# A change to a kernel

A Trainium2 kernel in raw Bass. Each change is traced through the code before it is run; then its result is given, and at the end why.

## The inputs

From the reference program:

~~~python
D_MODEL = 1024
BATCH = 1
SEQ = 512
DEPTH = 4
N_MIXERS = 3
EPS = 1e-6
N_GLA = (DEPTH + 2) // 3
N_SGU = (DEPTH + 1) // 3
N_FOX = DEPTH // 3
GLA_HEADS = 4
GLA_DK = D_MODEL // (2 * GLA_HEADS)
GLA_DV = D_MODEL // GLA_HEADS
GLA_KD = GLA_HEADS * GLA_DK
GLA_VD = GLA_HEADS * GLA_DV
GLA_RANK = 16
GLA_NORMALIZER = 16.0
GLA_CHUNK = 64
GLA_IN = 2 * GLA_KD + 2 * GLA_VD + GLA_RANK
SGU_WIDTH = D_MODEL
SGU_GROUPS = 4
SGU_GDIM = SGU_WIDTH // SGU_GROUPS
SGU_CHUNK = 128
SGU_IN = 3 * SGU_WIDTH
FOX_HEADS = 16
FOX_DH = 64
FOX_AD = FOX_HEADS * FOX_DH
FOX_BLOCK = 128
FOX_IN = 4 * FOX_AD + FOX_HEADS
FORGET_BIAS_INIT = 2.0
DEPTH_2 = 2
N_MIXERS_2 = 2
NEG_INF = -1e30
MIX_WIDTH = D_MODEL
TOK_WIDTH = 3 * MIX_WIDTH // 4
MEM_WIDTH = MIX_WIDTH // 4
DILATED_GROUPS = ((128, 1), (512, 4), (2048, 16))
ATT_HEAD_DIM = 64
ATT_HEADS = TOK_WIDTH // ATT_HEAD_DIM
HEADS_PER_GROUP = ATT_HEADS // len(DILATED_GROUPS)
BAND_BLOCK = 64
REL_BUCKETS = 32
REL_MAX_DIST = 1024
def setup_inputs(seed=0):
    out = dict(first_inputs(seed))
    for name, value in second_inputs(seed + 1).items():
        if name != "x":
            out[name + "_2"] = value
    return out
def setup_inputs(seed=0):
    import zlib
    import numpy as np
    out = dict(_drawn_inputs(seed))
    spreads = {}
    factors = {'fox_b_f': 75.176, 'dn_out_norm_2': 19.72, 'fox_g_q': 3.718, 'fox_g_k': 3.915}
    for name, (base, spread) in spreads.items():
        noise = np.random.default_rng([zlib.crc32(name.encode()), seed]).standard_normal(out[name].shape)
        drawn = base * np.exp(spread * noise) if base else spread * noise
        out[name] = jnp.asarray(drawn.astype(out[name].dtype))
    for name, factor in factors.items():
        out[name] = (out[name] * factor).astype(out[name].dtype)
    return out
~~~

## The kernel

This version passes the check below. Parts that the changes do not touch are left out, as marked.

~~~python
import itertools
from contextlib import ExitStack
import concourse.bass as bass
from concourse import mybir
F32 = mybir.dt.float32
F32R = mybir.dt.float32r
I8 = mybir.dt.int8
BF16 = mybir.dt.bfloat16
ALU = mybir.AluOpType
ACT = mybir.ActivationFunctionType
AX = mybir.AxisListType.X
P = 128
S = 512
TT = S // P
# ... lines 15 to 24 left out
LEVELS = [1, 2, 4, 8, 16, 32, 64]
SG, SGD = 4, 256
FH, FD = 16, 64
# ... lines 28 to 31 left out
MH, MD, ML = 4, 64, 256
# ... lines 33 to 41 left out
def program(nc, io, out):
    ctx = ExitStack()
    with ctx:
        def sb(name, shape, dt=F32):
            return ctx.enter_context(nc.sbuf_tensor(name, shape, dt))
        def sem(name):
            return ctx.enter_context(nc.semaphore(name))
        def sig(prefix, names):
            return Group(**{n: sem(f"{prefix}_{n}") for n in names.split()})
        PS = ctx.enter_context(nc.psum_tensor("PS", [P, 8, 512], F32))
        x = sb("x", [P, TT, D])
        with nc.sbuf_tensor("hT_a", [P, KT, S], F32) as hT_a, nc.sbuf_tensor("hT_b", [P, KT, S], F32) as hT_b:
# ... lines 54 to 56 left out
        with nc.sbuf_tensor("w_raw", [P, NS, CK, BW], F32) as w_raw:
# ... lines 58 to 73 left out
        hf = tmp[:].rearrange("p (a s) -> p a s", a=2)
# ... lines 75 to 149 left out
        def act_feed(upto):
            for n in range(fed.act, min(upto + 1, len(chunks))):
# ... lines 152 to 155 left out
                nc.scalar.activation(w_hi[:, n % NS, :, 0:m], w_raw[:, n % NS, :, 0:m], ACT.Copy).then_inc(w_hidone, 1)
# ... lines 157 to 319 left out
        def act_bands():
            nc.scalar.wait_ge(vecT_done, 2)
            nc.scalar.activation(band.rows[:], PS[0:AHG, 4:7, :], ACT.Copy).then_inc(band_rows, 1)
# ... lines 323 to 341 left out
        def region(stack, **shapes):
            e = ExitStack()
            made = {n: e.enter_context(nc.sbuf_tensor(f"{stack}_{n}", v[0], v[1] if len(v) > 1 else F32))
                    for n, v in shapes.items()}
            e.close()
            return Group(**made)
# ... lines 348 to 350 left out
        first_mod = [start.mod[:, 0:2, :], start.mod[:, 2:4, :]] + \
                    [z[:].rearrange("p (a k) s -> p a (k s)", a=2) for z in (hT_a, hT_b)]
# ... lines 353 to 456 left out
        def pre_act_cols(q, scale, nt, place):
            for k in range(KT):
# ... lines 459 to 462 left out
                nc.scalar.activation(hf[:, k % 2, 0:nt * P], place(k), ACT.Identity, scale=scale[:, k:k + 1],
                                     bias=0.0).then_inc(q.pre.hf, 1)
# ... lines 465 to 469 left out
        def pre_dve_cols(q, a_hi, a_lo, nt):
            for k in range(KT):
                nc.vector.wait_ge(q.pre.hf, q.kb + k + 1)
                then_dve(nc.vector.tensor_copy(a_hi[:, k, :], hf[:, k % 2, 0:nt * P]))
                nc.vector.tensor_tensor(a_lo[:, k, :], hf[:, k % 2, 0:nt * P], a_hi[:, k, :].bitcast(F32),
# ... lines 475 to 712 left out
        def gla_layer(i, j):
# ... lines 714 to 762 left out
            def pe():
                pe_ = nc.tensor
                def part(b, forms, c):
# ... lines 766 to 775 left out
                part(K, k_forms, 0)
# ... lines 777 to 780 left out
                for c in range(1, K.n):
                    part(K, k_forms, c)
# ... lines 783 to 864 left out
            def act():
# ... lines 866 to 868 left out
                a.activation(r.v[:, :, 0:BW], PS[:, 0:4, :], ACT.Copy).then_inc(ps_evac, 1)
                act_feed(ahead(Q))
                a.wait_ge(w_used, Q.last + 1)
                a.activation(r.qT[:], PS[:, 4:8, :], ACT.Copy, scale=float(GDK) ** -0.5).then_inc(ps_evac, 1)
# ... lines 873 to 883 left out
                a.activation(r.kT[:], PS[:, 0:4, :], ACT.Copy).then_inc(ps_evac, 1)
                act_feed(ahead(K) + 1)
                def take(u):
# ... lines 887 to 889 left out
                    if b is V1:
                        ins = a.activation(r.v[:, n, BW:2 * BW], src, ACT.Copy)
# ... lines 892 to 900 left out
                for h, g in heads:
                    for l in range(NE):
# ... lines 903 to 913 left out
                        if l == 1:
# ... lines 915 to 917 left out
                            a.activation(r.KXT[:].rearrange("p t s -> p (t s)"), PS[:, 2, :], ACT.Copy).then_inc(q.kxs, 1)
# ... lines 919 to 966 left out
            def dve():
# ... lines 968 to 1009 left out
                for h, g in heads:
                    def copy_level(l):
                        c = NE * g + l
                        v.wait_ge(*((q.pe_e, c + 1) if l else (q.dg, g + 1)))
                        mask = ident[:].bitcast(mybir.dt.int32) if l == 0 else lvl[:, l - 1, :]
# ... lines 1015 to 1018 left out
                        v.copy_predicated(r.AT[:], mask.unsqueeze(1).to_broadcast([P, TT, P]),
# ... lines 1020 to 1070 left out
        def sgu_layer(i, j):
# ... lines 1072 to 1100 left out
            def pe():
# ... lines 1102 to 1107 left out
                def part(b, c0, c1):
# ... lines 1109 to 1119 left out
                part(U0, 0, 2)
# ... lines 1121 to 1125 left out
                part(U0, 2, 4)
                t_.wait_ge(ps_evac, U0.ev)
                part(Z0, 0, 2)
                t_.wait_ge(q.wsTd, 1)
                t_.matmul(PS[:, 5, :], ones[:], r.wsT[:].rearrange("p g t -> p (g t)"), start=True, stop=True).then_inc(q.wsT, 1)
                part(Z0, 2, 4)
# ... lines 1132 to 1159 left out
            def pool():
                def mask():
# ... lines 1162 to 1164 left out
                pool_mod(i + 1, after_two=mask)
            def dve():
                v = nc.vector
                def mixed(k):
                    v.wait_ge(q.mix, k + 1)
                    m = PS[:, 4 + (k + 2) % 4, :].rearrange("p (c t) -> p c t", c=TT)
                    h = hf[:, k % 2, :]
                    then_dve(v.scalar_tensor_tensor(out=h.rearrange("p (c t) -> p c t", c=TT), in0=m, scalar=vcol("sgu_g", k, 1),
                                                    in1=r.cst[:, k:k + 1, :].to_broadcast([P, TT, P]), op0=ALU.mult, op1=ALU.add))
                    v.tensor_tensor(r.usT[:, k, :], r.usT[:, k, :], h, ALU.mult).then_inc(q.gated, 1)
# ... lines 1175 to 1206 left out
                for k in range(4):
                    mixed(k)
# ... lines 1209 to 1214 left out
                for k in range(4, KT):
                    mixed(k)
# ... lines 1217 to 1270 left out
        def fox_layer(i, j):
# ... lines 1272 to 1278 left out
            r = region(f"fox{j}", qT=([P, KT, S],), kT=([P, KT, S],), v=([P, TT, D],), szT=([P, KT, S],),
                       FR=([P, 4, S],), cm=([P, P],),
                       mask=([P, P], BF16), unit=([P, P], BF16), sums=([P, 4 * FH],), gains=([P, 8],),
# ... lines 1282 to 1301 left out
            units = [(2 * pair + e2, t) for pair in range(NP) for t in range(TT) for e2 in range(2)]
# ... lines 1303 to 1327 left out
            def pe():
# ... lines 1329 to 1339 left out
                def scores(u):
# ... lines 1341 to 1349 left out
                    for u2 in (u, u + 1):
                        t_.matmul(PS[:, u2 % 3, t * P:n], r.unit[:], r.mask[:], start=False, stop=True).then_inc(q.sc, 1)
# ... lines 1352 to 1383 left out
            def act():
                a = nc.scalar
                for n, b in zip(kinds, wb):
# ... lines 1387 to 1389 left out
                    if n < 4:
                        a.activation((r.qT, r.kT)[n // 2][:, 4 * (n % 2):4 * (n % 2) + 4, :], src, ACT.Copy).then_inc(ps_evac, 1)
                    elif n < 6:
                        a.activation(r.v[:, :, (n - 4) * BW:(n - 3) * BW], src, ACT.Copy).then_inc(ps_evac, 1)
# ... lines 1394 to 1404 left out
                def evac(u):
# ... lines 1406 to 1409 left out
                    a.activation(PT[:, u % 2, 0:(t + 1) * P], PS[:, 3 + u % 2, 0:(t + 1) * P], ACT.Copy).then_inc(q.pts, 1)
# ... lines 1411 to 1429 left out
            def dve():
# ... lines 1431 to 1449 left out
                v.tensor_copy(r.mask[:], r.cm[:]).then_inc(q.cmb, 1)
# ... lines 1451 to 1459 left out
                def gate(k):
                    v.wait_ge(q.pv, 2 * TT * (k + 1))
                    then_dve(v.tensor_tensor(hf[:, k % 2, :], PS[:, 5 + k % 2, :], r.szT[:, k, :], ALU.mult))
                    then_dve(v.tensor_copy(hT_hi[:, k, :], hf[:, k % 2, :]))
                    v.tensor_tensor(hT_lo[:, k, :], hf[:, k % 2, :], hT_hi[:, k, :].bitcast(F32), ALU.subtract).then_inc(q.os, 1)
# ... lines 1465 to 1481 left out
        mem_x = sig("mem", "landed sd xnd tr hf split")
# ... lines 1483 to 1495 left out
        def softmax_units(units, u0, s0, p0, buf):
# ... lines 1497 to 1538 left out
            def act(out_view, between=None):
                a = nc.scalar
                def evac(w):
# ... lines 1542 to 1544 left out
                    a.activation(PT[:, w.u % 2, 0:w.n], PS[:, 3 + w.u % 2, 0:w.n], ACT.Copy).then_inc(su.pts, 1)
                def take(w):
                    a.wait_ge(su.pv, w.u + 1)
                    dst, src = out_view(w, PS[:, 5 + w.pair % 2, :])
                    a.activation(dst, src, ACT.Copy).then_inc(su.po, 1)
# ... lines 1550 to 1597 left out
        att_s = sig("att", "bandm bands toe rt wrow e1 e2 wg wb ready am ae")
        def att_layer(l):
            q = Group(att_s)
# ... lines 1601 to 1608 left out
            r.pick = hf[:, 0, 0:256].rearrange("p (a t) -> p a t", t=TT)
            r.A = hf[:, 0, 256:352].rearrange("p (t c h) -> p t c h", t=TT, c=2)
            r.Ex = hf[:, 0, 352:400].rearrange("p (t h) -> p t h", t=TT)
            r.low = hf[:, 0, 400:416].rearrange("p (t h) -> p t h", t=TT)
# ... lines 1613 to 1682 left out
            def pe():
                t_ = nc.tensor
                def part(b, forms, c0, c1):
# ... lines 1686 to 1693 left out
                part(qk1, T_forms(qk1), 0, 2)
                pre_pe(mq, [(ps_evac, qk0.ev)], 2, halves_of)
                part(qk1, T_forms(qk1), 2, 4)
                t_.wait_ge(mem_x.hf, KT)
                part(qk2, T_forms(qk2), 0, 4)
# ... lines 1699 to 1729 left out
                def natural_order():
                    for t in range(TT):
                        mm = t_.matmul(PS[:, 7, 64 * t:64 * t + 64], hf[:, 1, t * P:(t + 1) * P], r.nd[:, :, AHG:AH, :], start=True, stop=True)
# ... lines 1733 to 1761 left out
            def act():
# ... lines 1763 to 1775 left out
                a.activation(dst, src, ACT.Copy, scale=0.125).then_inc(ps_evac, 1)
# ... lines 1777 to 1781 left out
                a.activation(r.qk[:, 4:6, :], PS[:, s:s + 2, :], ACT.Copy, scale=0.125)
                a.activation(r.qk[:, 6:8, :], PS[:, s + 2:s + 4, :], ACT.Copy).then_inc(ps_evac, 1)
                block_done(qk2)
                s = bank_set(qk2)
                a.activation(r.qk[:, 8:12, :], PS[:, s:s + 4, :], ACT.Copy).then_inc(ps_evac, 1)
                block_done(v0)
                s = bank_set(v0)
                a.activation(r.v[:, :, 0:256], PS[:, s:s + 4, 0:256], ACT.Copy).then_inc(ps_evac, 1)
                def fill_take(n):
                    a.wait_ge(*fill_made(n))
                    src = PS[:, fill_bank[n], :]
                    if n < 4:
                        ins = a.activation(r.v[:, n, 256:768], src, ACT.Copy)
                    elif n < 6:
                        ins = a.activation((r.mk, r.mv)[n - 4][:].rearrange("p a m -> p (a m)"), src, ACT.Copy)
                    else:
                        ins = a.activation(r.qm[:, n - 6, :], src, ACT.Copy, scale=0.125)
# ... lines 1799 to 1801 left out
                def between(u):
# ... lines 1803 to 1806 left out
                    if u == NU + 2:
                        a.wait_ge(q.e1, 1)
                        a.activation(r.Ex, r.Ex, ACT.Exp, scale=-1.0).then_inc(q.e2, 1)
# ... lines 1810 to 1817 left out
            def dve():
# ... lines 1819 to 1826 left out
                v.tensor_copy(hf[:, 1, :].rearrange("p (c r) -> p c r", r=4), ident[:].unsqueeze(2).to_broadcast([P, P, 4]))
                v.wait_ge(q.toe, 16 * AH)
                def lowest():
# ... lines 1830 to 1842 left out
                    ins.then_inc(q.e1, 1)
                def weights():
                    v.wait_ge(q.e2, 1)
# ... lines 1846 to 1853 left out
                def gate(n):
                    v.wait_ge(q.wrow, n + 1)
                    v.wait_ge(su.po, n + 1)
                    v.tensor_tensor(hf[:, n % 2, :], PS[:, 7, :], r.oT[:, n, :], ALU.mult).then_inc(q.wb, 1)
                    v.wait_ge(q.wb, n + 1)
                    then_dve(v.tensor_copy(hT_hi[:, n, :], hf[:, n % 2, :]))
                    v.tensor_tensor(hT_lo[:, n, :], hf[:, n % 2, :], hT_hi[:, n, :].bitcast(F32), ALU.subtract).then_inc(q.os, 1)
# ... lines 1861 to 1878 left out
        def ffn_layer(l, m):
# ... lines 1880 to 1883 left out
            NB = FF // 256
            q.xn = region(f"ffn{m}x", xn=([P, TT, D],)).xn
            w = io["ffn_w_gate_up_2"][m]
            wb = [add_block(w, [(0, 256 * c, 256), (256, FF + 256 * c, 256)], halves=c == 0) for c in range(NB)]
            ob = add_out(io["ffn_w_down_2"][m])
            q.ins, q.ob, q.halves, q.tok = wb, ob, True, None
            q.modulated, q.scale, q.bias = None, vcol("ffn_pre", KT * m), None
            q.a_hi, q.a_lo, q.out_ready = r.hi, r.lo, lambda c: (q.hid, NB * m + c + 1)
            q.grow, q.g_ready = grow.row, (grow.landed, 16 * (l - DEPTH + 1))
            def load():
                for n in range(wb[0].first, ob.last + 1):
                    sp_chunk(n)
            def pe():
                for b in wb[1:]:
                    pe_block(b, T_forms(b), hT_hi, hT_lo)
            def act():
                a = nc.scalar
                for n, b in enumerate(wb):
                    act_feed(ahead(b))
                    a.wait_ge(w_used, b.last + 1)
                    if n:
                        a.wait_ge(ps_evac, wb[n - 1].ev)
                    dst, src = evac_pair(b, 0, 2, r.sg[:])
                    a.activation(dst, src, ACT.Silu).then_inc(q.sg, 1)
            def pool():
                pool_gain(l, io["norm_ffn_post_2"][m:m + 1])
            def dve():
                v = nc.vector
                for n, b in enumerate(wb):
                    dve_feed(ahead(b))
                    v.wait_ge(q.sg, NB * m + n + 1)
                    if m + n:
                        v.wait_ge(q.hid, NB * m + n)
                    dst, src = evac_pair(b, 2, 4, hf)
                    v.tensor_tensor(dst, evac_pair(b, 0, 2, r.sg[:])[0], src, ALU.mult).then_inc(ps_evac, 1)
                    v.wait_ge(ps_evac, b.ev)
                    hi = r.hi[:, 2 * n:2 * n + 2, :]
                    then_dve(v.tensor_copy(hi, hf[:]))
                    v.tensor_tensor(r.lo[:, 2 * n:2 * n + 2, :], hf[:], hi.bitcast(F32), ALU.subtract).then_inc(q.hid, 1)
            return Group(q=q, load=load, pe=pe, act=act, pool=pool, dve=dve)
        def overlays(stack, common, *sets):
            e = ExitStack()
            make = lambda e, shapes: {n: e.enter_context(nc.sbuf_tensor(f"{stack}_{n}", v[0], v[1] if len(v) > 1 else F32))
                                      for n, v in shapes.items()}
            out = [Group(**make(e, common))]
            for shapes in sets:
                with ExitStack() as e2:
                    out.append(Group(**make(e2, shapes)))
            e.close()
            return out
        def dn_layer(l):
            q = sig("dn", "conv gdve gact gcol mask gr prep eg D Dx nt at "
                    "vte qg ti head root ve rm free")
            q.nrm = lens.nrm
            UN = FH * TT + AH * TT + 2 * MH * TT
            B = Group(xm=UN, pc=UN, xe=UN, te=UN, tm=UN, ym=UN, ve=0, sd=FH * TT + 2 * MH * TT,
                                rm=0, vm=0, sm=AH // 2, rr=AH // 2, os=KT * (DEPTH + 1), kte=0)
# ... lines 1941 to 1946 stand in the diff
            HP = NH
            NL = len(LEVELS)
            r, f_, m_, d_ = overlays(
                "dn", dict(qkvT=([P, 3 * HP, S],), szT=([P, HP, S],), oT=([P, 2, S],), low=([P, TT, 24],),
                           par=([P, 2, 12],), z=([P, TT, 12],), g=([P, TT, 12],), beta=([P, TT, 12],), nbeta=([P, TT, 12],),
                           G=([P, 2, TT, NH],), nE=([P, 2, TT, NH],), L=([P, TT, 12],), eL=([P, TT, 12],),
                           kd=([P, TT, 12],), eps=([P, 1],), tri=([P, 2, P],), cm=([P, 2, P],), zr=([P, P], F32R), sums=([P, 4 * NH],)),
                dict(xn=([P, 2, D],), raw=([P, 2, D],)),
                dict(hi=([P, KT, ML], F32R), lo=([P, KT, ML], F32R), qm=([P, 2, S],), mk=([P, 2, ML],), mv=([P, 2, ML],), zero=([P, ML],), P=([P, 3, ML],),
                     PT=([P, 2, ML],), mst=([P, 4, 4],)),
# ... lines 1957 to 1963 stand in the diff
            tile = lambda n: r.qkvT[:, HP * (n % 2) + n // 2, :]
            nh = norm_heads(Group(sq=L0, sum=2 * L0, root=1, rows=1, nrm=L0), 2 * NH, 1, 2, (0, 1), r.sums,
                            lambda n: d_.AT[:, 0, n % 2, :], tile, lambda n: 1.0 if n % 2 else float(P) ** -0.5,
                            (d_.TT[:, 0, 0, :], hT_hi[:, 5, :], hT_lo[:, 5, :]),
                            lambda n: identr[0:2 * NH, n:n + 1].to_broadcast([2 * NH, P]))
            gateT = m_.P[0:24, 0:2, :].rearrange("p a s -> p (a s)")
            mq = mem_norm(1, mem_raw, mem_n)
            w = io["dn_w_in_2"][0]
            kinds = (5, 0, 1, 2, 3, 4, 6)
            wb = [add_block(w, [(0, 5 * BW, BW)], halves=True)] + project(w, [BW * c for c in range(5)]) + \
                 [add_block(w, [(0, 3096, 256)])]
            kv = add_block(io["mem_w_kv_2"][1], [(0, 0, BW)])
            ob = add_out(io["dn_w_out_2"][0])
            q.ins, q.ob, q.halves, q.tok = wb, ob, True, None
            q.modulated, q.scale, q.bias = None, vcol("mix_pre", KT), None
            q.a_hi, q.a_lo, q.out_ready = hT_hi, hT_lo, None
            q.grow, q.g_ready = grow.row, (grow.landed, 16 * (l - DEPTH + 1))
            g_small = w.rearrange("(k p) n -> p k n", p=P)[:, :, 3072:3096]
            mu = memory_units(m_)
            mem = softmax_units(mu, FH * TT + AH * TT + MH * TT, FH * TT + MH * TT, 8, Group(P=m_.P, PT=m_.PT, st=None))
            def load():
                small_load(3, g_small, 24)
                for n in range(wb[0].first, ob.last + 1):
                    sp_chunk(n)
            def cs(c):
                return slice(c * P, (c + 1) * P)
            def mixed(a, lv, c, n=1):
                s = LEVELS[lv]
                at = a[:, 0, c * P:(c + 1) * P]
                chunk = [[P, n]] if n > 1 else []
# ... lines 1994 to 2025 stand in the diff
                if d:
                    t_.wait_ge(q.eg, 2 * n + 1)
                elif n >= 3:
                    t_.wait_ge(q.free, 2 * n - 4)
                for c in range(TT):
                    mm = t_.matmul(PS[:, 7, cs(c)], r.g[:, c, NH * d + n:NH * d + n + 1].to_broadcast([P, P]),
                                   r.tri[:, d, :], start=True, stop=True)
                mm.then_inc(q.gr, 1)
            def products_pe(n, m):
                t_ = nc.tensor
                if m == 0:
                    t_.wait_ge(q.eg, 2 * n + 2)
                for c in range(TT):
                    mm = t_.matmul(PS[:, (7, 4)[m], cs(c)], r.qkvT[:, HP + n, cs(c)], r.qkvT[:, (HP + n, n)[m], cs(c)], start=True, stop=True)
                mm.then_inc(q.prep, 1)
            def rows_pe(n, m):
                t_ = nc.tensor
                if m:
                    t_.wait_ge(q.vte, n + 1)
                for c in range(TT):
                    mm = t_.transpose(PS[:, 5, cs(c)], r.qkvT[:, (2 * HP + n, HP + n)[m], cs(c)], ident[:])
                mm.then_inc(q.prep, 1)
            def sums_pe(k):
                t_ = nc.tensor
                t_.wait_ge(q.root, 3 * k + 1)
                t_.wait_ge(q.free, 2 * k + 1)
                for c in range(TT):
                    mm = t_.matmul(PS[:, 6, c:c + 1], d_.sq[:, cs(c)], ones[:, 0:1], start=True, stop=True)
                mm.then_inc(q.head, 1)
            def spread_pe(k):
                t_ = nc.tensor
                t_.wait_ge(q.root, 3 * k + 3)
                if k < NH - 2:
                    t_.wait_ge(q.te, B.te + k + 3)
                for c in range(TT):
                    mm = t_.matmul(PS[:, 7, cs(c)], d_.rt[:, c:c + 1].to_broadcast([P, P]), ident[:], start=True, stop=True)
                mm.then_inc(q.head, 1)
            def upright_pe(n):
                t_ = nc.tensor
                t_.wait_ge(q.nt, n + 1)
                for c in range(TT):
                    mm = t_.transpose(PS[:, 7, cs(c)], NTs[n % 2][:, cs(c)], ident[:])
                mm.then_inc(q.tm, 1)
            def recur_pe(h, c, hop):
                t_ = nc.tensor
                for d in range(2):
                    cc = cs(c if d == 0 else TT - 1 - c)
                    i = (TT * h + c) * 2 + d
                    j = ((TT - 1) * h + c - 1) * 2 + d
                    if hop == 0:
                        if c == 0 and d == 0:
                            if h:
                                t_.wait_ge(q.root, 3 * h - 1)
                            t_.matmul(PS[:, 6, :], r.zr[0:1, :], r.zr[0:1, 0:1].to_broadcast([1, S]), start=True, stop=False)
                        if c == 1 and d == 0:
                            t_.wait_ge(q.qg, 2 * h + 2)
                        if c:
                            t_.wait_ge(q.sd, B.sd + j + 1)
                            t_.matmul(PS[:, 4 + d, 0:P], r.qkvT[:, HP + h, cc], d_.S[:, d, :], start=True, stop=True).then_inc(q.rm, 1)
                            qg = r.qkvT[:, h, cc] if d == 0 else d_.qg[:, h % 2, cc]
                            t_.matmul(PS[:, 6, cc], d_.S[:, d, :], qg, start=False, stop=False)
                    elif hop == 1:
                        if c:
                            t_.wait_ge(q.rr, B.rr + j + 1)
                        elif d == 0:
                            t_.wait_ge(q.pc, joined(h, NL - 1, 1))
                            t_.wait_ge(q.at, 2 * h + 2)
                            t_.wait_ge(q.kte, B.kte + h + 1)
                        rhs = d_.r[:, d, :] if c else d_.v[:, h % 2, cc]
                        t_.matmul(PS[:, 4 + d, P:2 * P], d_.TT[:, h % 2, 1 - d, cc], rhs, start=True, stop=True).then_inc(q.vm, 1)
                    else:
                        t_.wait_ge(q.ve, B.ve + i + 1)
                        if c < TT - 1:
                            kd = r.qkvT[:, 2 * HP + h, cc] if d == 0 else d_.ks[:, h % 2, cc]
                            t_.matmul(PS[:, 4 + d, 2 * P:3 * P], kd, d_.vn[:, d, :], start=True, stop=True).then_inc(q.sm, 1)
                        mm = t_.matmul(PS[:, 6, cc], d_.vn[:, d, :], d_.AT[:, h % 2, d, cc], start=False, stop=c == TT - 1 and d == 1)
                        if c == TT - 1 and d == 1:
                            mm.then_inc(q.head, 1)
            def pe():
# ... lines 2105 to 2116 left out
                t_.wait_ge(mem_x.hf, 2 * KT)
# ... lines 2118 to 2121 left out
                t_.wait_ge(q.mask, 4)
# ... lines 2123 to 2125 left out
                mem.pe([(q.mask, 4)])
# ... lines 2127 to 2137 left out
                for h in range(NH + 1):
                    n = h + 1
                    for lv in range(1, NL):
# ... lines 2141 to 2164 left out
                t_.wait_ge(q.os, B.os + KT)
            def conv_done(n):
                return 20 * (n + 1) if n < 4 else 90
            def act():
                a = nc.scalar
                for n, b in zip(kinds, wb):
# ... lines 2171 to 2184 left out
                    else:
                        a.activation(m_.qm[:], PS[:, s:s + 2, :], ACT.Copy, scale=0.125).then_inc(ps_evac, 1)
                a.wait_ge(q.gdve, 2)
                beta = r.low[:].rearrange("p t (d k h) -> p t d k h", d=2, k=2)
                a.activation(r.beta[:].rearrange("p t (d h) -> p t d h", d=2), beta[:, :, :, 1, :], ACT.Sigmoid)
                then_act(a.activation(r.g[:], r.z[:], ACT.Abs))
                then_act(a.activation(r.g[:], r.g[:], ACT.Exp, scale=-1.0))
                a.activation(r.par[:, 0, :], r.par[:, 0, :], ACT.Exp)
                a.activation(r.g[:], r.g[:], ACT.Ln, bias=1.0).then_inc(q.gact, 1)
                pre_act_rows(mq, lambda t: (mem_x.landed, 64), mem_raw, 2)
                pre_act_cols(mq, vcol("mem_norm", KT), 2, wide)
                act_feed(ahead(kv))
                a.wait_ge(w_used, kv.last + 1)
                s = bank_set(kv)
                a.activation(m_.mk[:], PS[:, s:s + 2, 0:ML], ACT.Copy)
                a.activation(m_.mv[:], PS[:, s + 2:s + 4, 0:ML], ACT.Copy).then_inc(ps_evac, 1)
                a.wait_ge(q.gdve, 4)
                a.activation(r.eL[:], r.L[:], ACT.Exp)
                a.activation(r.nE[:], r.G[:], ACT.Exp)
                a.activation(r.kd[:], r.kd[:], ACT.Exp).then_inc(q.gact, 1)
                mem.act(lambda w, src: (r.oT[:, w.local_pair, :], src))
                a.wait_ge(su.po, 10)
                nh.act(tile)
                def decay_act(n, d):
                    a.wait_ge(q.gr, 2 * n + d + 1)
                    a.wait_ge(q.D, 2 * n + d + 1)
                    if n:
                        a.wait_ge(q.qg, 2 * n)
                    a.activation(d_.eb[:] if d else ajunk[:], PS[:, 7, :], ACT.Exp).then_inc(q.eg, 1)
                    a.activation(decay(n, d), decay(n, d), ACT.Exp).then_inc(q.Dx, 1)
                def values_act(n):
                    a.wait_ge(q.prep, 4 * n + 3)
                    a.activation(d_.v[:, n % 2, :], PS[:, 5, :], ACT.Copy).then_inc(q.vte, 1)
                def upright_act(n):
                    a.wait_ge(q.tm, B.tm + n + 1)
                    a.wait_ge(q.at, 2 * n + 1)
                    a.activation(Ms[n % 2], PS[:, 7, :], ACT.Copy).then_inc(q.te, 1)
                def keys_act(n):
                    a.wait_ge(q.prep, 4 * n + 4)
                    for d in range(2):
                        kd = (r.qkvT[:, 2 * HP + n, :], d_.ks[:, n % 2, :])[d]
                        for c in range(TT):
                            ins = a.activation(kd[:, cs(c)], PS[:, 5, cs(c)], ACT.Identity,
                                               scale=r.kd[:, c, NH * d + n:NH * d + n + 1])
                    ins.then_inc(q.kte, 1)
                def recur_act(k, step):
                    for d in range(2):
                        c = step if d == 0 else TT - 1 - step
                        a.wait_ge(q.vm, B.vm + (TT * k + step) * 2 + d + 1)
                        a.activation(d_.vn[:, d, :], PS[:, 4 + d, P:2 * P], ACT.Identity,
                                     scale=r.beta[:, c, NH * d + k:NH * d + k + 1]).then_inc(q.ve, 1)
                for d in range(2):
                    decay_act(0, d)
                values_act(0)
                upright_act(0)
                keys_act(0)
                for h in range(NH + 1):
                    n = h + 1
# ... lines 2243 to 2251 stand in the diff
                            if lv == 2 or lv == 3:
                                decay_act(n, lv - 2)
                            if lv == 5:
                                values_act(n)
                            if lv == 6:
                                upright_act(n)
                                keys_act(n)
                        if h and lv == 6:
                            a.wait_ge(q.head, 3 * h - 1)
                            a.activation(d_.rt[:], PS[:, 6, 0:TT], ACT.Sqrt, scale=1.0 / P, bias=r.eps[:]).then_inc(q.root, 1)
                        if h and lv == TT:
                            a.wait_ge(q.head, 3 * h - 2)
                            if h > 1:
                                a.wait_ge(q.os, B.os + h - 1)
                            a.activation(d_.sq[:], PS[:, 6, :], ACT.Square).then_inc(q.root, 1)
            def pool():
                p = nc.gpsimd
                pool_gain(l, io["norm_mix_post_2"][1:2])
                p.wait_ge(*q.region_free)
                p.dma_start(r.par[:, 0, :], bass.AP(io["dn_a_log_2"].tensor, 0, [[0, P], [1, 12]])).then_inc(mem_x.landed, 16)
                p.dma_start(r.par[:, 1, :], bass.AP(io["dn_dt_bias_2"].tensor, 0, [[0, P], [1, 12]])).then_inc(mem_x.landed, 16)
                p.dma_start(mem_raw, io["mem_2"].rearrange("a (t p) d -> p (a t) d", p=P)).then_inc(mem_x.landed, 16)
                p.memset(r.eps[:], EPS)
                p.memset(m_.zero[:], 0.0)
                p.memset(m_.mst[:], 0.0).then_inc(q.mask, 1)
                for lv, s in enumerate(LEVELS):
                    lower, both = [lvl[:, n, :].rearrange("p (b h s) -> p b h s", h=2, s=s)[:, :, 0, :] for n in (NL + lv, lv)]
                    ins = p.tensor_copy(both, lower)
                ins.then_inc(q.mask, 1)
                for d, sgn in ((0, 1), (1, -1)):
                    then_pool(p.memset(r.tri[:, d, :], 1.0))
                    then_pool(p.memset(r.cm[:, d, :], 0.0))
                    p.affine_select(out=r.tri[:, d, :], in_=r.tri[:, d, :], compare_op=ALU.is_ge, fill=0.0, base=0,
                                    pattern=[[sgn, P]], channel_multiplier=-sgn)
                    p.affine_select(out=r.cm[:, d, :], in_=r.cm[:, d, :], compare_op=ALU.is_ge, fill=NEG, base=0,
                                    pattern=[[sgn, P]], channel_multiplier=-sgn).then_inc(q.mask, 1)
                p.wait_ge(su.po, 10)
                for n in range(NH):
                    if n >= 2:
                        p.wait_ge(q.xm, B.xm + nth(n - 2, NL - 1, 1))
                    for d in range(2):
                        ins = p.tensor_copy(Tms[n % 2][:, d, :].rearrange("p (c s) -> p c s", c=TT),
                                            ident[:].unsqueeze(1).to_broadcast([P, TT, P]))
                    ins.then_inc(q.ti, 1)
                    if n >= 2:
                        p.wait_ge(q.head, 3 * n - 5)
                    elif n == 0:
                        p.wait_ge(q.nrm, L0 + 1)
                    for d in range(2):
                        ins = p.tensor_copy(d_.TT[:, n % 2, d, :].rearrange("p (c s) -> p c s", c=TT),
                                            ident[:].unsqueeze(1).to_broadcast([P, TT, P]))
                    ins.then_inc(q.ti, 1)
                    p.wait_ge(q.eg, 2 * n + 2)
                    p.wait_ge(q.nrm, L0 + 2 * n + 1)
                    p.tensor_tensor(d_.qg[:, n % 2, :], d_.eb[:], r.qkvT[:, n, :], ALU.mult).then_inc(q.qg, 1)
                    p.wait_ge(q.prep, 4 * n + 2)
                    p.wait_ge(q.qg, 2 * n + 1)
                    p.tensor_tensor(r.qkvT[:, n, :], ajunk[:], r.qkvT[:, n, :], ALU.mult).then_inc(q.qg, 1)
            def dve():
# ... lines 2311 to 2350 left out
                v.scalar_tensor_tensor(out=r.g[:], in0=r.g[:], scalar=-1.0, in1=r.par[:, 0:1, :].to_broadcast([P, TT, 12]),
                                       op0=ALU.mult, op1=ALU.mult).then_inc(q.gdve, 1)
                pre_dve_rows(mq, mem_raw, 2)
                pre_dve_cols(mq, m_.hi, m_.lo, 2)
                dve_feed(ahead(kv))
                v.wait_ge(q.gcol, 1)
                v.tensor_copy(r.G[:].rearrange("p d t h -> p (d t h)"), PS[:, 7, 0:48])
                then_dve(v.tensor_copy(r.L[:].rearrange("p t h -> p (t h)"), PS[:, 7, 48:96]))
                for d in range(2):
                    ins = v.tensor_tensor(r.kd[:, :, NH * d:NH * d + NH], r.L[:, :, NH * d:NH * d + NH], r.G[:, d, :, :], ALU.subtract)
                ins.then_inc(q.gdve, 1)
                v.wait_ge(q.gact, 2)
                v.tensor_scalar(r.nE[:], r.nE[:], -1.0, None, ALU.mult).then_inc(q.gdve, 1)
                mem.dve()
                nh.dve()
                v.wait_ge(q.gdve, 5)
                v.wait_ge(q.nrm, L0 + 2 * NH)
                def decay_dve(n, d):
                    v.wait_ge(q.gr, 2 * n + d + 1)
                    for c in range(TT):
                        ins = v.scalar_tensor_tensor(out=decay(n, d)[:, cs(c)], in0=PS[:, 7, cs(c)],
                                                     scalar=r.G[:, d, c, n:n + 1], in1=r.cm[:, d, :],
                                                     op0=ALU.subtract, op1=ALU.add)
                    ins.then_inc(q.D, 1)
                def weigh_dve(n, d):
                    W = NTs[n % 2]
                    v.wait_ge(q.Dx, 2 * n + d + 1)
                    for c in range(TT):
                        if d == 0:
                            ins = v.tensor_scalar(W[:, cs(c)], decay(n, 0)[:, cs(c)], r.nbeta[:, c, n:n + 1], None, ALU.mult)
                        else:
                            ins = v.scalar_tensor_tensor(out=W[:, cs(c)], in0=decay(n, 1)[:, cs(c)],
                                                         scalar=r.nbeta[:, c, NH + n:NH + n + 1], in1=W[:, cs(c)],
                                                         op0=ALU.mult, op1=ALU.add)
                    then_dve(ins)
                def keys_dve(n):
                    v.wait_ge(q.prep, 4 * n + 1)
                    v.tensor_tensor(NTs[n % 2], NTs[n % 2], PS[:, 7, :], ALU.mult).then_inc(q.nt, 1)
                def queries_dve(n):
                    v.wait_ge(q.prep, 4 * n + 2)
                    for d in range(2):
                        v.tensor_tensor(d_.AT[:, n % 2, d, :], decay(n, d), PS[:, 4, :], ALU.mult).then_inc(q.at, 1)
                def neighbours_dve(n, side):
                    mask = lvl[:, 0, :].rearrange("p (b h) -> p b h", h=2).unsqueeze(1).to_broadcast([P, TT, P // 2, 2])
                    if side == 0:
                        v.wait_ge(q.ti, 2 * n + 2)
                        v.wait_ge(q.nt, n + 1)
                        into, off = d_.TT[:, n % 2], NTs[n % 2]
                    else:
                        v.wait_ge(q.te, B.te + n + 1)
                        into, off = Tms[n % 2], Ms[n % 2]
                    for e in range(2):
                        rows = into[:, e, :].rearrange("p (c b h) -> p c b h", c=TT, h=2)[:, :, :, e]
                        ins = v.copy_predicated(rows, mask[:, :, :, e], off.rearrange("p (c b h) -> p c b h", c=TT, h=2)[:, :, :, e])
                    if side:
                        ins.then_inc(q.pc, 1)
                def level_dve(h, lv):
# ... lines 2408 to 2417 stand in the diff
                        c = step if d == 0 else TT - 1 - step
                        v.wait_ge(q.rm, B.rm + ((TT - 1) * k + step - 1) * 2 + d + 1)
                        v.scalar_tensor_tensor(out=d_.r[:, d, :], in0=PS[:, 4 + d, 0:P], scalar=r.nE[:, d, c, k:k + 1],
                                               in1=d_.v[:, k % 2, cs(c)], op0=ALU.mult, op1=ALU.add).then_inc(q.rr, 1)
                def state_dve(k, step):
                    for d in range(2):
                        c = step if d == 0 else TT - 1 - step
                        j = ((TT - 1) * k + step) * 2 + d
                        v.wait_ge(q.sm, B.sm + j + 1)
                        new = PS[:, 4 + d, 2 * P:3 * P]
                        if step == 0:
                            v.tensor_copy(d_.S[:, d, :], new).then_inc(q.sd, 1)
                        else:
                            v.wait_ge(q.sd, B.sd + j - 1)
                            v.scalar_tensor_tensor(out=d_.S[:, d, :], in0=d_.S[:, d, :],
                                                   scalar=r.eL[:, c, NH * d + k:NH * d + k + 1], in1=new,
                                                   op0=ALU.mult, op1=ALU.add).then_inc(q.sd, 1)
                def gate_dve(k, part):
                    gated = r.szT[:, k, :]
                    if part == 0:
                        v.wait_ge(q.root, 3 * k + 1)
                        v.scalar_tensor_tensor(out=gated, in0=PS[:, 6, :], scalar=conv_cols[:, NCONV - 1:NCONV],
                                               in1=gated, op0=ALU.mult, op1=ALU.mult).then_inc(q.free, 1)
                    elif part == 1:
                        v.wait_ge(q.root, 3 * k + 2)
                        v.reciprocal(d_.rt[:], d_.rt[:]).then_inc(q.root, 1)
                    elif part == 2:
                        v.wait_ge(q.head, 3 * k + 3)
                        v.wait_ge(q.free, 2 * k + 1)
                        v.tensor_tensor(gated, gated, PS[:, 7, :], ALU.mult).then_inc(q.free, 1)
                    else:
                        v.wait_ge(q.free, 2 * k + 2)
                        then_dve(v.tensor_copy(hT_hi[:, k, :], gated))
                        v.tensor_tensor(hT_lo[:, k, :], gated, hT_hi[:, k, :].bitcast(F32), ALU.subtract).then_inc(q.os, 1)
                        v.wait_ge(q.os, B.os + k + 1)
                for d in range(2):
                    decay_dve(0, d)
                for d in range(2):
                    weigh_dve(0, d)
                keys_dve(0)
                queries_dve(0)
                for side in range(2):
                    neighbours_dve(0, side)
                for h in range(NH + 1):
                    n, k = h + 1, h - 1
                    for lv in range(1, NL):
                        if h and 2 <= lv <= TT:
                            residual_dve(k, lv - 1)
                        if h >= 2 and lv <= 2:
                            gate_dve(k - 1, lv + 1)
                        if n < NH:
                            if lv == 2 or lv == 3:
                                decay_dve(n, lv - 2)
                            if lv == 4 or lv == 5:
                                weigh_dve(n, lv - 4)
                            if lv == 5:
                                keys_dve(n)
# ... lines 2475 to 2489 left out
                for part in (2, 3):
                    gate_dve(NH - 1, part)
# ... lines 2492 to 2578 left out
~~~

## The check

Each version is built for the chip and then run in the instruction-level simulator with its race detector on. The run must end, and the outputs must be finite and agree with the reference within bounds. A version can fail by a data race, a semaphore race, a deadlock, NaN or inf, wrong values, a read of memory that it has not written, or a refusal by the build. The simulator fills memory that was never written with NaN and refuses most reads of bytes that still belong to an earlier tile.

## Change 1, to the kernel above

~~~diff
--- before.py
+++ after.py
@@ -1941,6 +1941,8 @@
             q.xm, q.pc, q.xe, q.te, q.tm, q.ym = su.sc, su.ttr, su.ex, su.pts, su.pt, su.pv
             q.sd = su.scl
             q.vm, q.sm, q.rr, q.os, q.kte = att_s.bandm, att_s.wrow, att_s.wb, operand_split, att_s.bands
+            q.pm, q.lc = att_s.e1, att_s.e2
+            B.pm = B.lc = 1
             q.st = stat
             L0 = 2 * (FH // 2)
             norm_front(q, l)
@@ -1957,7 +1959,8 @@
                 dict(v=([P, 2, S],), TT=([P, 2, 2, S],), AT=([P, 2, 2, S],), qg=([P, 2, S],), ks=([P, 2, S],),
                      W=([P, S],), eb=([P, S],), S=([P, 2, P],), r=([P, 2, P],), vn=([P, 2, P],), sq=([P, S],), rt=([P, TT],)))
             NTs, Ms = (d_.W[:], hT_a[:, 5, :]), (hT_b[:, 4, :], hT_b[:, 5, :])
-            Tms, XZ = (hT_a[:, 6:8, :], hf), hT_b[:, 6:8, :]
+            Tms = (hT_a[:, 6:8, :], hf)
+            X, Lm = hT_b[:, 6:8, 0:2 * P], hT_b[:, 6:8, 2 * P:4 * P]
             decay = lambda n, d: hT_a[:, 4, :] if d else Ms[n % 2]
             q.xn = region("dnx", xn=([P, TT, D],)).xn
             mem_raw, mem_n = f_.raw[:], f_.xn[:]
@@ -1994,32 +1997,39 @@
                 return bass.AP(at.tensor, at.offset, [list(at.ap[0])] + chunk + [[2 * s, P // (2 * s)], [S + s, 2], [1, s]])
             def nth(h, lv, g):
                 return 2 * ((NL - 1) * h + lv - 1) + g + 1
+            def made(h, lv, g, part):
+                return (2 * (2 * NL - 3)) * h + 4 * (lv - 1) + (2 * g + part + 1 if lv < NL - 1 else g + 1)
+            def moved(h, lv, g):
+                return 2 * (NL - 2) * h + 2 * (lv - 1) + g + 1
+            def left(h, lv, g):
+                return 2 * (NL - 2) * h + 2 * (lv - 1) + g + 1
             def joined(h, lv, g=0):
                 return B.pc + (2 * NL - 1) * h + (2 * lv + g if lv else 1)
             def invert_pe(h, lv, hop):
                 t_ = nc.tensor
                 g = hop % 2
-                TTh, Tm, NT, M = d_.TT[:, h % 2], Tms[h % 2], NTs[h % 2], Ms[h % 2]
+                TTh, Tm, NT = d_.TT[:, h % 2], Tms[h % 2], NTs[h % 2]
                 if hop < 2:
-                    t_.wait_ge(q.pc, joined(h, lv - 1, g))
-                    if lv == 1 and g == 0:
-                        t_.wait_ge(q.te, B.te + h + 1)
+                    if lv == 1:
+                        t_.wait_ge(q.pc, joined(h, 0))
+                    else:
+                        t_.wait_ge(q.pm, B.pm + moved(h, lv - 1, g))
                     for c in (2 * g, 2 * g + 1):
                         mm = t_.matmul(PS[:, g, P * (c % 2):P * (c % 2) + P], NT[:, cs(c)], mixed(Tm, lv, c), start=True, stop=True)
-                    if lv < NL - 1:
-                        for c in (2 * g, 2 * g + 1):
-                            mm = t_.matmul(PS[:, g, 256 + P * (c % 2):256 + P * (c % 2) + P], M[:, cs(c)], mixed(TTh, lv, c),
-                                           start=True, stop=True)
                     mm.then_inc(q.xm, 1)
                 else:
                     t_.wait_ge(q.xe, B.xe + nth(h, lv, g))
+                    Xg = lambda c: X[:, g, P * (c % 2):P * (c % 2) + P]
                     if lv < NL - 1:
+                        Lg = lambda c: Lm[:, g, P * (c % 2):P * (c % 2) + P]
                         for c in (2 * g, 2 * g + 1):
-                            mm = t_.matmul(PS[:, 2 + g, P * (c % 2):P * (c % 2) + P], XZ[:, g, 256 + P * (c % 2):256 + P * (c % 2) + P],
-                                           mixed(Tm, lv, c), start=True, stop=True)
+                            mm = t_.matmul(PS[:, 2 + g, P * (c % 2):P * (c % 2) + P], Lg(c), Xg(c), start=True, stop=True)
+                        mm.then_inc(q.ym, 1)
+                    else:
+                        t_.wait_ge(q.pc, joined(h, lv - 1, g))
+                        Lg = lambda c: mixed(TTh, lv, c)
                     for c in (2 * g, 2 * g + 1):
-                        mm = t_.matmul(PS[:, 2 + g, 256 + P * (c % 2):256 + P * (c % 2) + P], XZ[:, g, P * (c % 2):P * (c % 2) + P],
-                                       mixed(TTh, lv, c), start=True, stop=True)
+                        mm = t_.matmul(PS[:, 2 + g, 256 + P * (c % 2):256 + P * (c % 2) + P], Xg(c), Lg(c), start=True, stop=True)
                     mm.then_inc(q.ym, 1)
             def decay_pe(n, d):
                 t_ = nc.tensor
@@ -2243,9 +2253,11 @@
                     for lv in range(1, NL):
                         if h < NH:
                             for g in range(2):
-                                m = 512 if lv < NL - 1 else 256
+                                if lv < NL - 1:
+                                    a.wait_ge(q.pc, joined(h, lv - 1, g))
+                                    a.activation(Lm[:, g, :], mixed(d_.TT[:, h % 2], lv, 2 * g, 2), ACT.Copy)
                                 a.wait_ge(q.xm, B.xm + nth(h, lv, g))
-                                a.activation(XZ[:, g, 0:m], PS[:, g, 0:m], ACT.Copy).then_inc(q.xe, 1)
+                                a.activation(X[:, g, :], PS[:, g, 0:2 * P], ACT.Copy).then_inc(q.xe, 1)
                         if h and lv <= TT:
                             recur_act(h - 1, lv - 1)
                         if n < NH:
@@ -2408,10 +2420,11 @@
                     s = LEVELS[lv]
                     mask = lvl[:, lv, :].rearrange("p (b h s) -> p b h s", h=2, s=s).unsqueeze(1).to_broadcast([P, 2, P // (2 * s), 2, s])
                     for g in range(2):
-                        v.wait_ge(q.ym, B.ym + nth(h, lv, g))
                         new = [PS[:, 2 + g, m:m + 256].rearrange("p (c b h s) -> p c b h s", c=2, h=2, s=s) for m in (0, 256)]
                         if lv < NL - 1:
-                            v.copy_predicated(mixed(Tms[h % 2], lv, 2 * g, 2), mask, new[0])
+                            v.wait_ge(q.ym, B.ym + made(h, lv, g, 0))
+                            v.copy_predicated(mixed(Tms[h % 2], lv, 2 * g, 2), mask, new[0]).then_inc(q.pm, 1)
+                        v.wait_ge(q.ym, B.ym + made(h, lv, g, 1))
                         v.copy_predicated(mixed(d_.TT[:, h % 2], lv, 2 * g, 2), mask, new[1]).then_inc(q.pc, 1)
                 def residual_dve(k, step):
                     for d in range(2):
~~~

### Trace

1. Hunks in order.
 - Hunk 1: `q.pm, q.lc = att_s.e1, att_s.e2` with base 1.
 - Hunk 2: `XZ` (hT_b[:, 6:8, :]) splits into `X` (columns 0:256) and `Lm` (columns 256:512).
 - Hunk 3: counters `made`, `moved`, `left`. `invert_pe` drops the M products and the `q.te` wait. Hops 0 and 1 wait on `q.pm`. Hops 2 and 3 use `Lm` as stationary, and `q.ym` rises twice per group below the last level. Banks 0 to 3 are used.
 - Hunk 4: ScalarE copies `mixed(TT)` into `Lm` after a `q.pc` wait, then copies 256 columns of bank g into `X`.
 - Hunk 5: `level_dve` waits separately for part 0 and part 1, and raises `q.pm` after the Tm copy.

2. Semaphore bases. In the att layer, `ins.then_inc(q.e1, 1)` and the `Ex` activation's `.then_inc(q.e2, 1)` each print one increment, so base 1 fits one att layer. `q.lc` and `left` are not used by any printed line. VectorE is the raiser of e1 in both layers, as printed. ScalarE's `a.wait_ge(q.e1, 1)` is the earlier layer's wait. Nothing suspicious remains in the printed lines.

3. Counts for `q.pm`, with NL = 7. Levels 1 to 5 each raise it twice, so 10 per head. `moved(h, lv, g)` is 10h + 2(lv-1) + g + 1.
 - h=0, lv=2, g=0: the wait is 1 + 1 = 2, met by the first Tm copy.
 - h=0, lv=6, g=1: the wait is 1 + 10 = 11, met by the tenth.
 - h=1, lv=2, g=0: 12, the eleventh.
 The counts agree.

4. Counts for `q.ym`. Levels 1 to 5 raise 4 each and level 6 raises 2, so 22 per head, and 2*(2*7-3) = 22.
 - `made(0,1,0,0)` = 1, `made(0,1,0,1)` = 2, `made(0,1,1,0)` = 3.
 - `made(0,5,1,1)` = 20.
 - At level 6 the part is ignored: `made(0,6,0,1)` = 21 and `made(0,6,1,1)` = 22.
 TensorE issues hop 2 before hop 3 if the loop over hops ascends; that loop is in lines left out. The arithmetic matches that order.

5. Does the algebra still hold? A matmul gives lhsT.T @ rhs. The old part 0 was Z.T @ Tm with Z = M.T @ TTm, which is TTm.T @ M @ Tm. M is the transpose of NT (`upright_pe` transposes `NTs`), and X = NT.T @ Tm = M @ Tm. The new part 0 is Lm.T @ X = TTm.T @ M @ Tm, the same product. Part 1 is X.T @ TTm as before. Values agree.

6. The new ScalarE copy. `mixed(d_.TT[:, h % 2], lv, 2 * g, 2)` has free dims 2, P/(2s), 2, s. At lv=1 (s=2) that is 2*32*2*2 = 256 elements, and the output `Lm[:, g, :]` has 256. SBUF to SBUF fp32 is legal for ScalarE. There are four free dims, within the 4-D operand layout that the Trainium skill's SBUF page gives. Whether the builder demands equal shapes is not shown, so a small build risk stays open.

7. `Lm` ordering. ScalarE waits `q.pc` at `joined(h, lv-1, g)`. For lv=1 that is B.pc + 13h + 1, after both neighbour copies. For lv=2, g=0 it is B.pc + 13h + 2, the first TT copy. So TT is fresh. TensorE reads `Lm` after `q.xe`, raised by the X copy behind it on ScalarE's strict FIFO. Overwriting `Lm[:, g]` at lv+1 waits for `q.pc` of lv, which VectorE raises only after part 1 of `q.ym`, and that increment follows every read of `Lm` in that group. Closed.

8. `X` ordering at the last level, where no `q.pc` wait precedes the copy. ScalarE waits `q.xm` of level 6. TensorE raised that after hop 2+g of level 5 in its program order, and the tensor engine page says matmuls complete in program order. The reads are done.

9. The dropped `q.te` wait at lv=1. `q.pc` at `joined(h, 0)` comes from `neighbours_dve` side 1, which itself does `v.wait_ge(q.te, B.te + n + 1)`. M is no longer read by TensorE, so nothing else needs it. Tm is complete at that point. Closed.

10. Banks 0 and 1. TensorE at lv+1 writes bank g after `q.pm`, which follows `q.ym`, which follows `q.xe`, raised when ScalarE had finished reading bank g. Closed.

11. Banks 2 and 3 within one group. Take h=0, lv=1, g=0. TensorE waits `q.xe`, writes part 0 into `PS[:, 2, 0:256]`, and raises `mm.then_inc(q.ym, 1)` to B.ym + 1. No wait stands before its next lines, which write `PS[:, 2 + g, 256 + ...]`, columns 256:512 of the same bank 2. Meanwhile VectorE does `v.wait_ge(q.ym, B.ym + made(h, lv, g, 0))`, again B.ym + 1, and at once reads `new[0]` = `PS[:, 2, 0:256]` in `copy_predicated`.

12. Does anything order those two? The wait for part 1 (`made(..., 1)`, B.ym + 2) stands after the Tm copy on VectorE. On TensorE no wait for `q.pm` of this group stands between part 0 and part 1. So the VectorE read of bank 2 and the TensorE write of bank 2 start from the same event. All 128 partitions are involved, so the quadrants coincide. The columns are disjoint, but the Trainium skill's PSUM page says disjoint columns of one bank still collide, and that accesses must be guarded by bank and quadrant.

13. Did the old code avoid this? There, `q.ym` rose once, after both halves, and VectorE waited before either read. The surrounding code also orders at bank grain: `decay_act` waits on `q.D` before reading bank 7, although its first Exp does not use that result, and `gate_dve` part 0 waits for `q.root`, raised by the ScalarE Square that reads bank 6. The change removes this order for banks 2 and 3 at levels 1 to 5 of every head.

14. The next level's write to bank 2+g is ordered. For lv+1 below 6, `q.xe` follows ScalarE's `q.pc` wait; at level 6 TensorE waits `q.pc` itself. Thus the hole is only between the halves of one group.

15. Deadlock. ScalarE's added `q.pc` wait at level lv needs VectorE's level lv-1, which needs TensorE's part 1 of lv-1. Its own waits are only for earlier `q.xe` and, at level 6, earlier `q.pc`. No cycle appears in the printed lines.

16. Weighing. Counts, algebra, lifetimes and SBUF hazards close. The fault met first is the unordered pair in bank 2 at h=0, lv=1, g=0: TensorE writes the second half while VectorE reads the first. It recurs in every group below the last level. The shape question of step 6 is a lesser, unproved risk. The forecast is a PSUM bank conflict reported as a data race.

Verdict before the run: it fails with a data race (chance of passing: 14 in 100).

### Result

The version failed with a data race.

~~~text
PsumBankConflict: PSUM bank conflict (core 0): DVE READ(PS) and the earlier PE WRITE(PS) both use PSUM bank 2, partitions 0-31, and nothing orders them: the earlier instruction is PE instruction #8573 and engine DVE is only synchronized with PE instructions through #8571.
Prior Instruction I-15310 :  PE Matmult out=[dt.float32@PS_set+1408:[[4096, 128], [1, 128]]] in=[dt.float32@hT_b_set+3456:[[4096, 128], [1, 128]], dt.float32@hT_b_set+3200:[[4096, 128], [1, 128]]] start_tensor_calc=True stop_tensor_calc=True tile_size=(128, 128) tile_position=(0, 0)  update:S[su_pv]++1
Current Instruction I-22223 : DVE CopyPredicated wait:S[su_pv]>=145 out=[dt.float32@hT_a_set+3072:[[4096, 128], [4, 64], [514, 2], [1, 2]]] in=[dt.int8@lvl_set+128:[[1792, 128], [0, 2], [1, 128]], dt.float32@PS_set+1024:[[4096, 128], [1, 256]]]  update:S[att_e1]++1
~~~

## Trying a fix

Steps 11 and 12 found this fault. `su_pv` (`q.ym`) `>=145` is 144 + `made(0, 1, 0, 0)`. The earlier PE instruction #8573 writes `PS_set+1408`, bank 2 column 384, the second matmul of part 1. DVE is synchronized only through #8571, the end of part 0. A repair must give the two halves different banks.

~~~diff
--- before.py
+++ after.py
@@ -2024,5 +2024,5 @@
                         Lg = lambda c: Lm[:, g, P * (c % 2):P * (c % 2) + P]
                         for c in (2 * g, 2 * g + 1):
-                            mm = t_.matmul(PS[:, 2 + g, P * (c % 2):P * (c % 2) + P], Lg(c), Xg(c), start=True, stop=True)
+                            mm = t_.matmul(PS[:, g, 256 + P * (c % 2):256 + P * (c % 2) + P], Lg(c), Xg(c), start=True, stop=True)
                         mm.then_inc(q.ym, 1)
                     else:
@@ -2421,5 +2421,5 @@
                     mask = lvl[:, lv, :].rearrange("p (b h s) -> p b h s", h=2, s=s).unsqueeze(1).to_broadcast([P, 2, P // (2 * s), 2, s])
                     for g in range(2):
-                        new = [PS[:, 2 + g, m:m + 256].rearrange("p (c b h s) -> p c b h s", c=2, h=2, s=s) for m in (0, 256)]
+                        new = [PS[:, b, 256:512].rearrange("p (c b h s) -> p c b h s", c=2, h=2, s=s) for b in (g, 2 + g)]
                         if lv < NL - 1:
                             v.wait_ge(q.ym, B.ym + made(h, lv, g, 0))
~~~

Part 0 moves to columns 256:512 of bank g. TensorE writes it after `q.xe`, so ScalarE's read of that bank is over, and writes the bank again only after `q.pm` or, for the next head, `q.pc`. Part 1 keeps bank 2 + g, whose next write follows `q.pc`. Both halves of the split wait stay, with no count changed. The remaining risk is a left-out user of banks 0 and 1, or a second fault hidden so far; both look small. Chance of passing: 87 in 100.

The patched version passed the check.

The run confirms that the race is gone in the simulator; the patched version was not run on a chip. The patch cures the fault and gives up nothing of the change: `q.ym` still rises twice, and the Tm copy can still start before part 1 ends. The cause's "must give the two halves different banks" is false: one wait for both halves would also order the accesses. The two edits were not tested singly.

## Why change 1 failed

Two engines need ordering per PSUM bank and quadrant, not per address; the rule is from the Trainium skill's PSUM page and the message. Before the change, the single `q.ym` increment after both halves protected these lines. By that page an overlapping TensorE write and VectorE read raises `PSUM_COLLISION` and mostly gives the reader wrong data, so a chip could return wrong results (not run).

The trace in hindsight. The forecast of the trace was right. Step 11 decided it, and step 12 supplied the bank rule.

Step 1 is loose: "Hops 0 and 1 wait on `q.pm`" is false at lv 1, where the code waits `q.pc` at `joined(h, 0)`; steps 9 and 3 use the right split. "Hops 2 and 3 use `Lm` as stationary" is true only of part 0 below the last level: in part 1 `Xg(c)` is stationary and `Lm` is moving, and at level 6 `Lm` is not used.

The counts of steps 3 and 4 recompute: 10 `q.pm` and 22 `q.ym` increments per head. The patched version settles the shape doubt of step 6, since it keeps that ScalarE copy and passed. Steps 4 and 8 rest on the order of hops, which is in left-out lines.

To carry over. When one completion increment is split into two so that a reader may start earlier, check whether the producer's remaining writes fall in the same PSUM bank and quadrants as that read; disjoint columns do not make it safe.
